# A change to a kernel

A Trainium2 kernel in raw Bass. Each change is traced through the code before it is run; then its result is given, and at the end why.

## The inputs

From the reference program:

~~~python
D_MODEL = 1024
BATCH = 1
SEQ = 512
DEPTH = 1
N_MIXERS = 2
HEAD_DIM = 64
MIX_WIDTH = 3 * D_MODEL // 4
MEM_WIDTH = D_MODEL - MIX_WIDTH
MEM_HEADS = 4
MEM_HEAD_DIM = MEM_WIDTH // MEM_HEADS
MEM_TOKENS = 256
RWKV_HEADS = MIX_WIDTH // HEAD_DIM
DECAY_LORA = 64
ICLR_LORA = 64
GATE_LORA = 128
RWKV_COLS = 3 * MIX_WIDTH + DECAY_LORA + ICLR_LORA + GATE_LORA
RWKV_IN = RWKV_COLS + MEM_WIDTH
DIFF_HEADS = MIX_WIDTH // (2 * HEAD_DIM)
DIFF_IN = 3 * MIX_WIDTH + MEM_WIDTH
D_FF = 4 * D_MODEL
N_RWKV_LAYERS = (DEPTH + N_MIXERS - 1) // N_MIXERS
N_DIFF_LAYERS = DEPTH // N_MIXERS
Q_BLOCK = 128
RMS_EPS = 1e-6
GN_EPS = 64e-5
DEPTH_2 = 2
FOX_HEADS = 8
NSA_HEADS = 8
NSA_KV_GROUPS = 2
NSA_GROUP_SIZE = NSA_HEADS // NSA_KV_GROUPS
CMP_BLOCK = 32
CMP_STRIDE = 16
SLC_BLOCK = 64
N_SELECT = 16
WINDOW = 512
POOL_WINDOWS = (2, 4, 8, 16)
POOL_GROUP = D_MODEL // len(POOL_WINDOWS)
FFN_HIDDEN = -(-8 * D_MODEL // (3 * 256)) * 256
NEG_INF = -1e30
BIG = 1e30
def setup_inputs(seed=0):
    out = dict(first_inputs(seed))
    for name, value in second_inputs(seed + 1).items():
        if name != "x":
            out[name + "_2"] = value
    return out
def setup_inputs(seed=0):
    import zlib
    import numpy as np
    out = dict(_drawn_inputs(seed))
    spreads = {}
    factors = {'mem_norm_g': 8.0,
     'mem_q_norm_g': 8.0,
     'mem_k_norm_g': 8.0,
     'rw_w2': 16.469,
     'rw_a0': 12.544,
     'rw_lnx_b': 44.094,
     'norm_ffn_g': 3.296,
     'rw_k_k': 37.716,
     'rw_k_a': 8.0,
     'rw_lnx_g': 8.0,
     'nsa_cmp_pe_2': 17.749,
     'norm_g_2': 4.953,
     'fox_b_f_2': 4.501,
     'pool_scale_2': 7.909}
    for name, (base, spread) in spreads.items():
        noise = np.random.default_rng([zlib.crc32(name.encode()), seed]).standard_normal(out[name].shape)
        drawn = base * np.exp(spread * noise) if base else spread * noise
        out[name] = jnp.asarray(drawn.astype(out[name].dtype))
    for name, factor in factors.items():
        out[name] = (out[name] * factor).astype(out[name].dtype)
    return out
~~~

## The kernel

This version passes the check below. Parts that the changes do not touch are left out, as marked.

~~~python
from collections import namedtuple
from contextlib import ExitStack
from itertools import product as pairs_of
import concourse.bass as bass
from concourse import mybir
F32 = mybir.dt.float32
F32R = mybir.dt.float32r
ALU = mybir.AluOpType
ACT = mybir.ActivationFunctionType
AX = mybir.AxisListType
P = 128
T = 512
D = 1024
KT = D // P
TT = T // P
M = 256
HD = 64
# ... lines 18 to 22 left out
RING = 2
AHEAD = 2 * RING
PW = 256
# ... lines 26 to 38 left out
    at, out = 0, {}
# ... lines 40 to 46 left out
class Kernel:
    def __init__(self, nc, ctx, ins, out):
        self.nc, self.ins, self.out = nc, ins, out
        self.n_blocks, self.given_back = 0, []
        def sb(name, shape):
# ... lines 52 to 57 stand in the diff
        self.ident = sb("identity", [P, P])
        self.ones = sb("ones", [P, P])
        self.head_ones = sb("head_ones", [P, P])
# ... lines 61 to 64 left out
        self.ps = ctx.enter_context(nc.psum_tensor("psum", [P, 8, BANK], F32))
        self.panel_landed = [ctx.enter_context(nc.semaphore(f"panel_landed_{s}")) for s in range(RING)]
        self.panel_high, self.panel_low, self.panel_used = (
# ... lines 68 to 83 left out
        ins, self.phases, self.first_panel = self.ins, [], {}
# ... lines 85 to 115 left out
        self.n_panels = sum(x[1] for x in self.phases)
# ... lines 117 to 127 left out
    def load_panels(self, sp, until):
        until = min(until, self.n_panels)
        start = 0
        for name, n, view, kind in self.phases:
            lo, hi = max(self.loaded, start), min(until, start + n)
            g0, start = start, start + n
            def load(i, j, g0=g0, view=view, kind=kind):
                slot, g = (g0 + j) % RING, g0 + j
                src, kt, width = view(i, j) if kind == "chunks" else view(4 * i + j)
                if not isinstance(i, int) or g + 4 * i >= RING:
                    sp.wait_ge(self.panel_low, 4 * i + (g - RING + 1))
# ... lines 139 to 156 left out
    def split_high(self, act, g0, i, j):
        g = g0 + j
        if isinstance(i, int) and g + 4 * i >= self.n_panels:
            return
        slot, n = g % RING, self.panel_columns(g + 4 * i if isinstance(i, int) else g)
        if not isinstance(i, int) or g + 4 * i >= RING:
            act.wait_ge(self.panel_used, 4 * i + (g - RING + 1))
        act.wait_ge(self.panel_landed[slot], 32 * i + 16 * (g // RING + 1))
        if isinstance(i, int) and g + 4 * i in self.two_part:
            act.wait_ge(self.second_landed[self.two_part.index(g + 4 * i)], 16)
        act.copy(self.w_hi[:, slot, 0:n], self.ring[:, slot, 0:n]).then_inc(self.panel_high, 1)
    def split_low(self, dve, g0, i, j):
        g = g0 + j
        if isinstance(i, int) and g + 4 * i >= self.n_panels:
            return
        slot, n = g % RING, self.panel_columns(g + 4 * i if isinstance(i, int) else g)
        dve.wait_ge(self.panel_high, 4 * i + (g + 1))
        dve.tensor_tensor(self.w_lo[:, slot, 0:n], self.ring[:, slot, 0:n], self.w_hi[:, slot, 0:n],
                          ALU.subtract).then_inc(self.panel_low, 1)
# ... lines 176 to 199 left out
    def sb(self, name, shape, dtype=F32):
        return self.ctx.enter_context(self.k.nc.sbuf_tensor(f"{self.name}_{name}", shape, dtype))
# ... lines 202 to 211 left out
    for at in range(done, n):
# ... lines 213 to 215 left out
class Steps:
    def __init__(self, f, name, steps):
        self.sem, self.n, self.at = f.sem(name), len(steps), {s: i for i, s in enumerate(steps)}
        self.next = 0
    def begin(self, eng):
        eng.sem_inc(self.sem, self.n)
# ... lines 222 to 226 left out
    def wait(self, eng, name, rnd, back=0):
        eng.wait_ge(self.sem, self.n * rnd + (self.n * (1 - back) + self.at[name] + 1))
# ... lines 229 to 282 left out
        at, size = self.next_place, 4
# ... lines 284 to 307 left out
def front(k, t, block, scan):
    nc, ps, ins, f, slab = k.nc, k.ps, k.ins, t.f, t.slab
# ... lines 310 to 314 left out
    heads, scale = 4, HD ** -0.5
# ... lines 316 to 337 left out
    scored, topped, negated, exped, inverted, weighed, turned, copied, mixed, placed = sems(
# ... lines 339 to 341 left out
    def group_done(eng, s):
        if s % 2:
            eng.wait_ge(k.panel_used, s // 2 + 1)
        else:
            eng.wait_ge(made, s // 2 + 1)
# ... lines 347 to 406 left out
    def _(act):
# ... lines 408 to 411 left out
        def token_root(i, tile, junk, landed, col, squared, logged, rooted):
            act.wait_ge(landed, 16)
            here = t.sums[:, col:col + 1]
# ... lines 415 to 440 left out
        for s, (kind, b) in enumerate(groups):
# ... lines 442 to 500 left out
            if s in scores_at:
# ... lines 502 to 505 left out
                for q in range(TT):
                    act.activation(t.probs[:, q, :], ps[:, 4 + q // 2, (q % 2) * M:(q % 2 + 1) * M], ACT.Exp,
                                   bias=top[:, h, q:q + 1], scale=scale, accum_out=total[:, h, q:q + 1]).then_inc(exped, 1)
# ... lines 509 to 517 left out
    def _(dve):
# ... lines 519 to 542 left out
        for s, (kind, b) in enumerate(groups):
# ... lines 544 to 547 left out
            if s in moved:
                c = moved.index(s)
                z, here = t.z[:, c % 2, :], slab[:, b, :]
# ... lines 551 to 728 left out
    nc, ps, f, slab, lw, rate = k.nc, k.ps, t.f, t.slab, t.lw, t.rate
# ... lines 730 to 1138 left out
class Close:
# ... lines 1140 to 1176 left out
        ps, slab, lw, state = self.k.ps, self.slab, self.lw, self.state
# ... lines 1178 to 1253 left out
    def root(self, act, p):
# ... lines 1255 to 1257 left out
        here = self.rstd[:, p % 2, :]
        act.activation(here, self.k.ps[:, 6 + p % 2, :], ACT.Ln, bias=self.k.eps[:, 1:2]).then_inc(self.logged, 1)
        act.wait_ge(self.logged, p + 1)
        act.activation(here, here, ACT.Exp, scale=-0.5).then_inc(self.rooted, 1)
    def dve(self, dve):
        ps, slab, rate, state = self.k.ps, self.slab, self.rate, self.state
# ... lines 1264 to 1271 left out
        def scale(i):
            p = self.order[i]
            dve.wait_ge(self.rooted, i + 1)
            dve.scalar_tensor_tensor(slab[:, SLAB_K + p, :], ps[:, i, :], self.gain[:, p:p + 1], self.rstd[:, i % 2, :],
                                     ALU.mult, ALU.mult).then_inc(self.scaled, 1)
# ... lines 1277 to 1327 left out
    def halves(self, b, at=slice(None)):
# ... lines 1329 to 1388 left out
HALF = T // 2
# ... lines 1390 to 1467 left out
    def split_high(self, act, u):
        if u is None:
            return
        pos, j = self.units[u]
        act.wait_ge(*self.used(u - 4))
        if self.is_seven(pos) and j in (1, 2):
            act.wait_ge(self.summed, 4 * self.nth[pos] + 2 * j)
        else:
            self.landed(act, pos)
        for source, high, low in self.parts(u):
            last = act.copy(high, source)
        last.then_inc(self.k.panel_high if self.is_last(u) else self.high, 1)
    def split_low(self, dve, u):
        if u is None:
            return
        pos, j = self.units[u]
        if self.is_last(u):
            dve.wait_ge(self.k.panel_high, self.g0 + pos + 1)
        else:
            dve.wait_ge(self.high, self.ordinal(u) + 1)
        for source, high, low in self.parts(u):
            last = dve.tensor_tensor(low, source, high, ALU.subtract)
        last.then_inc(self.k.panel_low if self.is_last(u) else self.low, 1)
# ... lines 1491 to 1498 left out
        at = (self.base + 2 * self.first[pos] + 2 * (i // per)) % 8 * 2 * PW + i % per * PW + m * P
        return [w[:, at:at + P] for w in self.flat]
    def bank(self, pos, n, width=HALF):
# ... lines 1502 to 1613 left out
    def split_high(self, act, q, n, to, *ready):
        lo, hi = self.groups(q)[n]
        for wait in ready:
            act.wait_ge(*wait)
        if hi > 4:
            act.wait_ge(self.turned, 4 * q + hi - 4)
        if lo == 0:
            act.copy(self.aside[:, 0, q, :], self.tile(q)[:, 0, :])
            lo = 1
        act.copy(to[:, lo - 1:hi - 1, :], self.tile(q)[:, lo:hi, :]).then_inc(self.high, 1)
    def split_low(self, dve, q, n, to, to_high):
        lo, hi = self.groups(q)[n]
        dve.wait_ge(self.high, self.first(q) + n + 1)
        if lo == 0:
            dve.tensor_tensor(self.aside[:, 1, q, :], self.tile(q)[:, 0, :], self.aside[:, 0, q, :], ALU.subtract)
            lo = 1
        dve.tensor_tensor(to[:, lo - 1:hi - 1, :], self.tile(q)[:, lo:hi, :], to_high[:, lo - 1:hi - 1, :],
                          ALU.subtract).then_inc(self.low, 1)
# ... lines 1632 to 1634 left out
class Middle(Banks):
    def __init__(self, k, f, mix, mix_at, attention_from, attention_to):
# ... lines 1637 to 1643 left out
        self.quads, at = place("quads", [P, 2, 4, HALF], F32, mix_at)
        self.part, at = place("part", [P, T], F32, at)
        self.sums, at = place("sums", [P, 3, 4, P], F32, at)
        if at > attention_from:
            raise ValueError(f"the feed-forward layer's tiles end at {at}, the mixes' at {attention_from}")
        x, at = [], attention_from
        for q in range(KT // 2):
            here, at = place(f"x_{q}", [P, 2, 7, HALF], F32R, at)
# ... lines 1652 to 1655 left out
        odd_hi, at = place("hidden_high_odd", [P, KT, T], F32R, at)
        odd_lo, at = place("hidden_low_odd", [P, KT, T], F32R, at)
# ... lines 1658 to 1660 left out
        even_lo, at = place("hidden_low_even", [P, KT, T], F32R, at_lo)
# ... lines 1662 to 1666 left out
        self.op_hi, at = place("operand_high", [P, KT, T], F32R, attention_to)
        self.op_lo, at = place("operand_low", [P, KT, T], F32R, at)
        self.by_token, at = place("rstd_by_token", [P, TT], F32, at)
        self.total, at = place("square_total", [P, T], F32, -(-at // 32) * 32)
# ... lines 1671 to 1698 left out
    def halves(self, b, at=slice(None)):
# ... lines 1700 to 1708 left out
class FirstOutput:
# ... lines 1710 to 1737 left out
    def act(self, act):
        k, sums, stream, turner = self.k, self.sums, self.stream, self.turner
        for i in range(KT // 2):
            to = self.t.x_hi[i]
# ... lines 1742 to 1769 left out
    def dve(self, dve):
        k, sums, stream, turner = self.k, self.sums, self.stream, self.turner
        for i in range(KT // 2):
            to, to_high = self.t.x_lo[i], self.t.x_hi[i]
# ... lines 1774 to 1795 left out
    def emit(self, block):
        @block.tensor
        def _(pe):
            self.pe(pe)
        @block.scalar
        def _(act):
            self.act(act)
        @block.vector
        def _(dve):
            self.dve(dve)
        @block.gpsimd
        def _(pool):
            self.pool(pool)
# ... lines 1809 to 1817 left out
class FeedForward:
# ... lines 1819 to 1822 left out
        self.last = len(FFN) - 1
        self.after = stream.g0 + len(FFN)
# ... lines 1825 to 1830 left out
        at = 2 * (p % CHUNK)
# ... lines 1832 to 1834 left out
    def pe(self, pe):
# ... lines 1836 to 1877 left out
        outs = 2 * stream.nth[self.last] + 2
# ... lines 1879 to 1902 left out
    def hidden_high(self, act, pos):
        p = FFN[pos][1]
        if p >= 2 * CHUNK:
            act.wait_ge(self.k.panel_used, self.stream.g0 + FFN.index(("out", p // CHUNK - 2, CHUNK - 1)) + 1)
# ... lines 1907 to 1909 left out
    def act(self, act):
        k, stream, sums = self.k, self.stream, self.sums
        for pos in range(len(FFN) + 1):
            here, before = self.kind(pos), self.kind(pos - 1)
            if pos == 3:
                act.wait_ge(sums.counted, 1)
                act.activation(k.rstd[:], k.ps[:, 7, :], ACT.Ln, bias=k.eps[:, 0:1], scale=1.0 / D).then_inc(sums.logged, 1)
# ... lines 1917 to 1971 left out
    def take(self, dve, pos):
        k, n, (_, c, o) = self.k, self.stream.nth[pos], FFN[pos]
        for m in range(2):
# ... lines 1975 to 1980 left out
            dve.tensor_tensor(self.t.part[:], self.stream.bank(pos, m, T), k.rstd[:], ALU.mult).then_inc(self.freed, 1)
            dve.wait_ge(self.freed, 2 * n + m + 1)
            x = k.xT[:, 2 * o + m, :]
            dve.tensor_tensor(x, x, self.t.part[:], ALU.add).then_inc(self.added, 1)
            if c == CHUNKS - 1 and pos == self.last:
                self.next_x.low_of(dve, 2 * o + m)
    def dve(self, dve):
        k, stream, sums = self.k, self.stream, self.sums
        for pos in range(len(FFN)):
            here, before, after = (self.kind(n) for n in (pos, pos - 1, pos + 1))
# ... lines 1991 to 2039 left out
    def emit(self, block):
        @block.tensor
        def _(pe):
            self.pe(pe)
        @block.scalar
        def _(act):
            self.act(act)
        @block.vector
        def _(dve):
            self.dve(dve)
        @block.gpsimd
        def _(pool):
            for pos in range(2, CHUNK + 1):
                self.stream.sum_quarters(pool, pos)
ATTN_IN = ("cmp", "opens", "doubles", "fq0", "fq1", "fk0", "fk1", "nq0", "nq1", "fv0", "fv1", "tokens")
def attn_project(k, t, block, a, x, mid_done, ahead):
    ps, ins, g0, heads, f = k.ps, k.ins, k.first_panel["attn_in"], t.mix, t.f
    n_panels = len(ATTN_IN)
# ... lines 2058 to 2099 left out
    def group_done(eng, s):
        n, m = groups[s]
        if m or ATTN_IN[n] == "opens":
            eng.wait_ge(k.panel_used, g0 + n + 1)
        else:
            eng.wait_ge(made, n + 1 - sum(name == "opens" for name in ATTN_IN[:n]))
# ... lines 2106 to 2142 left out
    def _(pe):
        def columns(bank, w, m, width, first=False):
# ... lines 2145 to 2165 left out
        for s, (n, m) in enumerate(groups):
# ... lines 2167 to 2179 left out
            if s == last_values:
                cmp.back(pe, 0)
                pe.wait_ge(cmp.floored, 5)
                pe.wait_ge(*freed(n_panels - 3))
                ahead.scores(pe, 0, (0, 1, 2))
            if s == last_values + 1:
                cmp.back(pe, 1)
                pe.wait_ge(*freed(n_panels - 2))
# ... lines 2188 to 2190 left out
            last.then_inc(k.panel_used if m or name == "opens" else made, 1)
# ... lines 2192 to 2216 left out
    def _(act):
        k.split_high(act, g0, 0, 2)
        act.wait_ge(x.counted, 2)
        act.activation(k.rstd[:], ps[:, 7, :], ACT.Ln, bias=k.eps[:, 0:1], scale=1.0 / D).then_inc(x.logged, 1)
        act.wait_ge(x.logged, 1)
        act.activation(k.rstd[:], k.rstd[:], ACT.Exp, scale=-0.5).then_inc(x.rooted, 1)
        act.activation(t.by_token[:], ps[:, 6, 0:TT], ACT.Ln, bias=k.eps[:, 0:1], scale=1.0 / D).then_inc(token_logged, 1)
# ... lines 2224 to 2227 left out
        for s, (n, m) in enumerate(groups):
            name = ATTN_IN[n]
            if name in tokens_kind:
                bank = ps[:, 2 * pair(n) + m, :].rearrange("p (t c) -> p t c", t=2)
                group_done(act, s)
                for i in range(2):
                    tile = 2 * m + i
                    by = t.by_token[:, tile:tile + 1]
                    if name == "tokens":
                        act.mul(a.vs[:, tile, :], bank[:, i, 0:P], by)
                        last = act.mul(a.vw[:, tile, :], bank[:, i, P:PW], by)
                    else:
                        c = PW * int(name[2])
                        last = act.mul(a.fv[:, tile, c:c + PW], bank[:, i, :], by)
# ... lines 2242 to 2248 stand in the diff
                for rows, to in parts_of(s)[0]:
                    act.copy(to, raw_of(s)[rows]).then_inc(high, 1)
            if name == "opens":
                act.wait_ge(landed, 16)
                act.wait_ge(opened, 1)
                act.activation(u, u, ACT.Identity, bias=a.b_f[:]).then_inc(biased, 1)
# ... lines 2255 to 2259 left out
                act.activation(soft, soft, ACT.Ln, bias=k.eps[0:FOX_H, 3:4]).then_inc(softened, 1)
# ... lines 2261 to 2276 left out
                cmp.copy(act, 1)
            if s == first_values + 1:
                cmp.exps(act, 0)
# ... lines 2280 to 2287 stand in the diff
        dve.wait_ge(x.rooted, 1)
        dve.wait_ge(cut, 2)
        dve.tensor_copy(a.pick[:], a.pick32[:]).then_inc(picked, 1)
        dve.tensor_scalar(a.steep[:], k.rstd[:], 0.0, None, ALU.mult).then_inc(steep_zero, 1)
        for s, (n, m) in enumerate(groups):
            name, bank = ATTN_IN[n], ps[:, 2 * pair(n) + m, :]
            if name not in tokens_kind:
# ... lines 2295 to 2297 left out
                elif name == "opens":
# ... lines 2299 to 2303 left out
                    at = 2 * int(name[2]) + m
                    last = dve.scalar_tensor_tensor(raw_of(s), bank, a.nq_scale[:, at:at + 1], k.rstd[:], ALU.mult, ALU.mult)
# ... lines 2306 to 2312 stand in the diff
                for g in range(GROUPS):
                    cmp.lower(dve, g)
                for g in range(GROUPS):
                    cmp.weigh(dve, g)
            if s in parted:
# ... lines 2318 to 2320 left out
                for rows, hi, to in parts_of(s)[1]:
                    dve.tensor_tensor(to, raw_of(s)[rows], hi, ALU.subtract).then_inc(low, 1)
# ... lines 2323 to 2345 left out
class Compressed:
# ... lines 2347 to 2349 left out
        self.lowest, self.total, self.weight = a.cmp_lowest, a.cmp_total, a.cmp_weight
# ... lines 2351 to 2354 left out
    def z(self, g):
        return self.room[:, 4 + g, :]
# ... lines 2357 to 2384 left out
    def exps(self, act, g):
        act.wait_ge(self.floored, 4 * g + 4)
        for h in range(self.heads):
            z = self.by_block(self.z(g))[:, :, h, :]
            last = act.activation(z, z, ACT.Exp, scale=-slope(self.heads * g + h))
        last.then_inc(self.exped, 1)
    def weigh(self, dve, g):
        total, weight = self.total[:, g], self.weight[:, g]
        dve.wait_ge(self.exped, g + 1)
        dve.tensor_reduce(total, self.by_block(self.z(g)), AX.X, ALU.add).then_inc(self.clamped, 1)
        dve.wait_ge(self.clamped, 3 * g + 1)
        dve.tensor_scalar(total, total, 1e-30, None, ALU.max).then_inc(self.clamped, 1)
        dve.wait_ge(self.clamped, 3 * g + 2)
        dve.reciprocal(weight, total).then_inc(self.clamped, 1)
        dve.wait_ge(self.clamped, 3 * g + 3)
        gate = self.a.gates[:, :, 3 * self.heads * g:3 * self.heads * (g + 1):3]
        dve.tensor_tensor(weight, weight, gate, ALU.mult).then_inc(self.weighted, 1)
    def scale(self, pool, g):
        z = self.by_block(self.z(g))
        pool.wait_ge(self.weighted, g + 1)
        pool.tensor_tensor(z, z, self.weight[:, g].unsqueeze(3).broadcast_to([P, TT, self.heads, 32]), ALU.mult).then_inc(self.scaled, 1)
# ... lines 2406 to 2419 left out
class TokenSteps:
    def __init__(self, k, a, heads, f):
        self.k, self.a, self.heads = k, a, heads
        self.cmp = Compressed(k, a, heads, f)
        self.steps = [("fox", i) for i in range(FOX_H // 2)]
        self.steps += [(kind, i) for i in range(NSA_H // 2) for kind in ("slc", "win")]
        self.n, self.slots = len(self.steps), 4
# ... lines 2427 to 2430 left out
        self.z_at = {3: 0, 2: 512, 0: 896, 1: 1024}
        self.w_at = {0: 0, 1: 512, 3: 896, 2: 1024}
# ... lines 2433 to 2445 stand in the diff
        return self.steps[s][0] != "slc"
    def heads_before(self, s):
        return sum(self.last_of_head(x) for x in range(s))
    def block_of(self, s):
        return self.steps[s][1] + (0 if self.steps[s][0] == "fox" else FOX_H // 2)
# ... lines 2451 to 2455 left out
    def scores(self, pe, s, which=range(5)):
        a, (kind, i) = self.a, self.steps[s]
        g = i // 2
        for bank in which:
# ... lines 2460 to 2473 left out
    def lower(self, dve, u):
        a, s, e, at = self.a, u // 2, u % 2, u % self.slots
        kind, h = self.steps[s][0], 2 * self.steps[s][1] + e
# ... lines 2477 to 2480 left out
        if s == self.steps.index(("slc", 0)):
            dve.wait_ge(self.masked, 4)
        for t in self.tiles[e]:
            bank, c = self.s_at[e][t]
# ... lines 2485 to 2491 stand in the diff
        if u >= self.slots:
            act.wait_ge(self.weighted, u - self.slots + 1)
# ... lines 2494 to 2500 stand in the diff
            last.then_inc(self.exped, 1)
    def weigh(self, dve, u):
        s, at = u // 2, u % self.slots
        (kind, i), weight = self.steps[s], self.weight[:, at, :]
        dve.wait_ge(self.exped, u + 1)
        if u >= self.slots:
            dve.wait_ge(self.scaled, u - self.slots + 1)
        if kind == "fox":
            dve.reciprocal(weight, self.total[:, at, :]).then_inc(self.weighted, 1)
        else:
            dve.reciprocal(weight, self.total[:, at, :]).then_inc(self.inverted, 1)
# ... lines 2512 to 2529 stand in the diff
        n = self.n_pieces * s + i
        for u in sorted({2 * s + e for e, _, _ in self.piece_parts[i]}):
            pe.wait_ge(self.scaled, u + 1)
            pe.wait_ge(self.scaled_a, u + 1)
            pe.wait_ge(self.scaled_v, u + 1)
        if n >= 2:
            pe.wait_ge(*self.copied(n - 2))
        for e, j, c in self.piece_parts[i]:
# ... lines 2538 to 2544 stand in the diff
        bank, to = self.k.ps[:, self.turn_bank + n % 2, :], self.w_T
        eng.wait_ge(self.turned, n + 1)
        if s:
            eng.wait_ge(self.mixed, s)
        if i == 2:
            bank, to = bank.rearrange("p (e c) -> p e c", e=2), to[:, :, self.w_at[2]:self.w_at[2] + 2 * P]
        else:
            c = self.w_at[self.piece_parts[i][0][1]]
            to = to[:, self.piece_parts[i][0][0], c:c + T]
        (eng.copy if i in self.by_act else eng.tensor_copy)(to, bank).then_inc(self.copied(n)[0], 1)
    def mix(self, pe, s):
        a, (kind, i) = self.a, self.steps[s]
# ... lines 2557 to 2562 left out
        outs = [self.k.ps[e * HD:(e + 1) * HD, self.out_bank, :] for e in range(2)]
        if kind == "slc":
            for e in range(2):
                v, w = self.cmp.values(2 * i + e)
                pe.matmul(outs[e], v, w, start=True, stop=False)
        for j in range(TT):
            for e in range(2):
                v = {"fox": a.fv[:, j, (2 * i + e) * HD:(2 * i + e + 1) * HD] if kind == "fox" else None,
                     "slc": a.vs[:, j, (i // 2) * HD:(i // 2 + 1) * HD], "win": a.vw[:, j, (i // 2) * HD:(i // 2 + 1) * HD]}[kind]
                last = pe.matmul(outs[e][:, j * P:T], v, self.w_T[:, e, self.w_at[j]:self.w_at[j] + T - j * P],
                                 start=kind == "fox" and j == 0, stop=kind != "slc" and j == TT - 1)
        last.then_inc(self.mixed, 1)
    def keep(self, dve, s):
# ... lines 2576 to 2582 stand in the diff
            pe.wait_ge(*values_ready)
            for s in range(self.n):
                for i in range(self.n_pieces):
                    self.turn(pe, s, i)
                if s + 2 < self.n:
                    self.scores(pe, s + 2)
# ... lines 2589 to 2598 stand in the diff
                    self.lower(dve, 2 * s + 2)
                    self.lower(dve, 2 * s + 3)
                    self.weigh(dve, 2 * s + 2)
                if s:
                    self.keep(dve, s - 1)
                self.copy_piece(dve, s, 1)
# ... lines 2605 to 2630 stand in the diff
            pool.memset(a.past[:], 0.0).then_inc(self.masked, 1)
            pool.wait_ge(self.masked, 1)
            pool.affine_select(out=a.past[:], in_=a.past[:], pattern=[[-1, T]], compare_op=ALU.is_ge, fill=BIG, base=T - P,
# ... lines 2634 to 2636 left out
            for u in range(2 * self.n):
                if u == 2:
                    pool.wait_ge(*values_ready)
# ... lines 2640 to 2644 left out
def attention_layer(k, mixed, mixed_at, mix):
# ... lines 2646 to 2648 left out
    with Phase(k, "attn_all") as g:
        attention_from = nc.sbuf_base
        a = Attention(g)
        with Phase(k, "compress") as c:
            a.add_early(nc, c, mixed_at)
            with Phase(k, "middle") as f:
                t = Middle(k, f, mixed, mixed_at, attention_from, nc.sbuf_base)
                with nc.Block() as block:
# ... lines 2657 to 2662 left out
                    stream = Stream(k, t, k.first_panel["ffn"], [(kinds[n[0]], KT) for n in FFN], t.sums)
                    turner = Turner(t, "turner", t.pair_tiles, t.x_aside, fine=(KT // 2 - 1,))
                    first = FirstOutput(k, t, mix, sums, ffn_gain, stream, turner)
                    first.emit(block)
                    x = NormOperand(t, "attn", norm_gain, t.mix[:, 0:2, :], t.next_total)
                    ffn = FeedForward(k, t, sums, first, stream, turner, x)
                    ffn.emit(block)
# ... lines 2670 to 2676 stand in the diff
    def __init__(self, k, f, base, heads):
        self.heads = heads
        super().__init__(f)
        self.k = k
        end = base
        def place(name, shape, dtype, offset=None):
# ... lines 2683 to 2686 left out
            if offset is None:
                offset, end = end, end + size
            return k.nc.alloc_sbuf_tensor_at(f"tail_{name}", shape, dtype, offset=offset), offset
# ... lines 2690 to 2694 left out
        self.mixed, _ = place("mixed", [P, KT, T], F32)
# ... lines 2696 to 2711 left out
        self.before, _ = place("band_before", [P, 4, 16], F32, at_sums + 4 * 8 * P)
# ... lines 2713 to 2728 left out
    def halves(self, b, at=slice(None)):
# ... lines 2730 to 2732 left out
class Project:
    def __init__(self, k, t, name, kts, x, gain, after):
        self.k, self.t, self.name, self.x, self.gain, self.after = k, t, name, x, gain, after
        self.chunks, at = [], 0
# ... lines 2737 to 2745 left out
    def split_high(self, act, j):
        if j < 4 * self.n:
            self.k.split_high(act, self.g0, 0, j)
        else:
            for u in (2 * (j - 4 * self.n), 2 * (j - 4 * self.n) + 1):
                self.after.split_high(act, u)
    def split_low(self, dve, j):
        if j < 4 * self.n:
            self.k.split_low(dve, self.g0, 0, j)
        else:
            for u in (2 * (j - 4 * self.n), 2 * (j - 4 * self.n) + 1):
                self.after.split_low(dve, u)
    def pe(self, pe):
        k, ps, n, x = self.k, self.k.ps, self.n, self.x
# ... lines 2760 to 2771 left out
        for i in range(3):
            slot = self.pair(i)
            self.t.claim(pe, slot, (self.squared, 2 * i + 2))
            for c, (k0, kn) in enumerate(self.chunks):
                for m in range(2):
                    last = columns(i, c, m, 2 * slot + m, whole, range(kn), i == m == 0)
                    if m:
                        last.then_inc(k.panel_used, 1)
# ... lines 2780 to 2783 left out
        for c in range(n - self.held):
# ... lines 2785 to 2787 left out
            last.then_inc(k.panel_used, 1)
        for h, at in enumerate(PARTS):
            for c in range(n - self.held, n):
                kn = self.chunks[c][1]
                for m in range(2):
# ... lines 2793 to 2798 left out
                    if h == LAST and m == 1:
                        last.then_inc(k.panel_used, 1)
# ... lines 2801 to 2803 left out
        at, t = PARTS[h], self.t
# ... lines 2805 to 2813 left out
    def act(self, act):
        k, t, n = self.k, self.t, self.n
        whole = slice(0, T)
        for i in range(3):
            for c in range(n):
                self.split_high(act, n * i + c + 2)
            for m in range(2):
                b = 2 * i + m
                if m:
                    act.wait_ge(k.panel_used, self.g0 + n * (i + 1))
# ... lines 2824 to 2832 left out
    def evict(self, act, h):
        at, k, t = PARTS[h], self.k, self.t
        for m in range(2):
            if h == LAST and m:
                act.wait_ge(k.panel_used, self.g0 + 4 * self.n)
# ... lines 2838 to 2842 left out
    def root(self, act, h):
        at, k, t = PARTS[h], self.k, self.t
        act.wait_ge(self.counted, h + 1)
        act.activation(t.post[:, at], k.ps[:, 7, at], ACT.Ln, bias=k.eps[:, 0:1], scale=1.0 / D).then_inc(self.logged, 1)
        act.wait_ge(self.logged, h + 1)
        act.activation(t.post[:, at], t.post[:, at], ACT.Exp, scale=-0.5).then_inc(self.rooted, 1)
    def late_high(self, act, which=slice(None)):
        for g in range(4 * self.n + 2 - self.held, 4 * self.n + 2)[which]:
            self.split_high(act, g)
    def late_low(self, dve, which=slice(None)):
# ... lines 2853 to 2870 left out
        at, t = PARTS[h], self.t
# ... lines 2872 to 2889 left out
    def emit(self, block):
        @block.tensor
        def _(pe):
            self.pe(pe)
        @block.scalar
        def _(act):
            self.act(act)
        @block.vector
        def _(dve):
            self.dve(dve)
class Intake:
    def __init__(self, k, t, name, before, gain=None):
        self.k, self.t, self.before, self.gain = k, t, before, gain
# ... lines 2903 to 2906 left out
        at, t = PARTS[h], self.t
# ... lines 2908 to 2911 left out
    def add_of(self, dve, h, j):
        at, x = PARTS[h], self.k.xT
        dve.wait_ge(self.parted, KT // 2 * h + j + 1)
        two = x[:, 2 * j:2 * j + 2, at]
        dve.tensor_tensor(two, two, self.t.mixed[:, 2 * j:2 * j + 2, at], ALU.add).then_inc(self.taken, 1)
    def wait_taken(self, eng, h, b):
        eng.wait_ge(self.taken, KT // 2 * h + b // 2 + 1)
    def low_of(self, dve, h, b):
        at, t = PARTS[h], self.t
# ... lines 2921 to 2923 left out
    def high_of(self, act, h, b):
        at, t = PARTS[h], self.t
        self.wait_taken(act, h, b)
        act.mul(t.operand(b, h)[0], self.k.xT[:, b, at], self.gain[:, b:b + 1]).then_inc(self.high, 1)
# ... lines 2928 to 2963 left out
class Differences:
# ... lines 2965 to 2967 left out
    def gain_pair(self, act, q):
# ... lines 2969 to 2971 left out
        for odd in range(2):
            b = 2 * q + odd
            act.mul(r[:, 2 * odd:2 * odd + 2, :].rearrange("p h t -> p (h t)"), self.t.k.xT[:, b, :], self.gain[:, b:b + 1]).then_inc(self.gained, 1)
# ... lines 2975 to 2983 left out
    def split_high(self, act, q):
        act.wait_ge(self.turned, 4 * q + 4)
        act.copy(self.t.x_hi[:, q, 4:8, :], self.t.pair_tiles[q % 2][:, 4:8, :]).then_inc(self.high, 1)
    def split_low(self, dve, q):
        dve.wait_ge(self.high, q + 1)
        dve.tensor_tensor(self.t.x_lo[:, q, 4:8, :], self.t.pair_tiles[q % 2][:, 4:8, :], self.t.x_hi[:, q, 4:8, :], ALU.subtract).then_inc(self.low, 1)
    def parted(self, pe, q):
        pe.wait_ge(self.low, q + 1)
class Gated:
# ... lines 2993 to 2995 left out
        self.name, self.g0, self.last = name, k.first_panel[name], len(GATED) - 1
# ... lines 2997 to 3014 left out
        at = 2 * (p % (2 * DOWN_CHUNK))
# ... lines 3016 to 3031 left out
        for h, at in enumerate(PARTS):
# ... lines 3033 to 3087 left out
        at = 2 * DOWN_CHUNK * (c % 2) + i
# ... lines 3089 to 3112 left out
    def end_pe(self, pe):
        k, stream, end, kn = self.k, self.stream, GATED_END, GATED_KTS[-1]
        def part(pos, o, h, i, m):
# ... lines 3116 to 3149 left out
        at = self.before_end()
        self.t.owners = [[(self.gathered, at + 8)], [(self.gathered, at + 10)], [(self.gathered, at + 12)]]
    def count(self, pe, h):
        at, t = PARTS[h], self.t
# ... lines 3154 to 3269 left out
        at = PARTS[h] if h is not None else slice(0, T)
# ... lines 3271 to 3279 left out
        at, k, t = PARTS[h], self.k, self.t
# ... lines 3281 to 3284 left out
    def late_high(self, act, which=slice(None)):
# ... lines 3286 to 3289 left out
    def late_low(self, dve, which=slice(None)):
# ... lines 3291 to 3420 left out
        at, o, m = PARTS[h] if h is not None else slice(0, T), b // 2, b % 2
# ... lines 3422 to 3427 left out
        block = self.t.mixed[:, b, at]
# ... lines 3429 to 3432 left out
        at = PARTS[h] if h is not None else slice(0, T)
# ... lines 3434 to 3449 left out
    def emit(self, block, before):
        x = self.x
        x.before = before
        @block.tensor
        def _(pe):
            self.pe(pe, x, before)
        @block.scalar
        def _(act):
            self.act(act, x, before)
        @block.vector
        def _(dve):
            self.dve(dve, x, before)
        @block.gpsimd
        def _(pool):
            self.pool(pool)
POOL_WINDOWS = (2, 4, 8, 16)
class PoolMixer:
    def __init__(self, k, t, before, gain, post_gain):
        self.k, self.t, self.before, self.gain, self.post_gain = k, t, before, gain, post_gain
        self.scale = k.col_b[:, ROW_B["pool_scale_2"]:ROW_B["pool_scale_2"] + KT]
# ... lines 3470 to 3497 left out
    def bands(self, block):
        k, t = self.k, self.t
        @block.gpsimd
        def _(pool):
# ... lines 3502 to 3507 left out
            for g, w in enumerate(POOL_WINDOWS):
                here = t.band[:, g]
# ... lines 3510 to 3535 left out
        at, t = PARTS[h], self.t
# ... lines 3537 to 3539 left out
        last = pe.matmul(self.k.ps[:, 7, at], self.k.ones[:], t.z_square(0, h), start=True, stop=True)
        last.then_inc(self.counted, 1)
    def root(self, act, h):
        at, k, t = PARTS[h], self.k, self.t
# ... lines 3544 to 3550 left out
        t, at = self.t, PARTS[h]
# ... lines 3552 to 3558 left out
    def channels(self, pe, h):
        k, t, ps = self.k, self.t, self.k.ps
        slots = [self.pair(n) for n in self.z_pairs[h]]
# ... lines 3562 to 3601 left out
        t, ps = self.t, self.k.ps
# ... lines 3603 to 3620 left out
        k, t, ps = self.k, self.t, self.k.ps
# ... lines 3622 to 3657 left out
    def emit(self, block):
        k, t, x, before = self.k, self.t, self.x, self.before
        @block.tensor
        def _(pe):
            pe.wait_ge(self.built, 3 * len(POOL_WINDOWS) + KT)
            for h in range(2):
                self.channels(pe, h)
                self.tokens(pe, h)
        @block.scalar
        def _(act):
            def square(h, b):
                x.wait_taken(act, h, b)
                at = PARTS[h]
                act.activation(t.token_square(b, h), k.xT[:, b, at], ACT.Square).then_inc(self.x_squared, 1)
            for b in range(KT):
                square(0, b)
                if b == 1:
                    before.evict(act, 1)
                if b == 5:
                    before.root(act, 1)
            before.late_high(act, slice(0, 1))
            self.root_tokens(act, 0)
            self.scale_first(act, 0)
            for half in range(2):
                for b in range(4 * half, 4 * half + 4):
                    square(1, b)
                self.evict(act, 0, range(4 * half, 4 * half + 4))
            before.late_high(act, slice(1, None))
            self.root_tokens(act, 1)
            self.scale_first(act, 1)
            self.root(act, 0)
            self.scale_second(act)
            self.evict(act, 1, (0, 1))
        @block.vector
        def _(dve):
            x.adds(dve, 0, lambda j: before.add(dve, 1) if j == 1 else None)
            self.sum_tokens(dve, 0)
            x.adds(dve, 1, lambda j: self.scale_second_early(dve) if j == 1 else None)
            self.sum_tokens(dve, 1)
            self.sum_y(dve, 0)
            before.late_low(dve)
def store_out(k, t, block, before):
    ps = k.ps
# ... lines 3701 to 3768 left out
        at = ROW_B["norm_g_2"] + (4 * layer + n) * KT
# ... lines 3770 to 3791 left out
def build(nc, ins, out):
    with ExitStack() as ctx:
        k = Kernel(nc, ctx, ins, out)
        k.output_stored = ctx.enter_context(nc.semaphore("output_stored"))
        with Phase(k, "mixer0") as mixer:
            base = nc.sbuf_base
            mixed = mixer.sb("mixed", [P, KT, T])
# ... lines 3799 to 3820 left out
~~~

## The check

Each version is built for the chip and then run in the instruction-level simulator with its race detector on. The run must end, and the outputs must be finite and agree with the reference within bounds. A version can fail by a data race, a semaphore race, a deadlock, NaN or inf, wrong values, a read of memory that it has not written, or a refusal by the build. The simulator fills memory that was never written with NaN and refuses most reads of bytes that still belong to an earlier tile.

## Change 1, to the kernel above

~~~diff
--- before.py
+++ after.py
@@ -52,6 +52,7 @@
             return ctx.enter_context(nc.sbuf_tensor(name, shape, F32))
         self.ring = sb("weight_ring", [P, RING, KT * PW])
         self.xT = sb("residual_T", [P, KT, T])
+        self.parts_at = -(-nc.sbuf_base // 32) * 32
         self.w_hi = ctx.enter_context(nc.sbuf_tensor("weight_high", [P, RING, KT * PW], F32R))
         self.w_lo = ctx.enter_context(nc.sbuf_tensor("weight_low", [P, RING, KT * PW], F32R))
         self.rstd = sb("rstd", [P, T])
@@ -2242,7 +2243,7 @@
                 last.then_inc(by_act, 1)
             else:
                 done_by_dve += 1
-            if n and (m or name == "opens") and n < n_panels - 1:
+            if n and (m or name == "opens") and n < n_panels - 2:
                 k.split_high(act, g0, 0, n + 2)
             if s in parted:
                 act.wait_ge(by_dve, done_by_dve)
@@ -2280,8 +2281,12 @@
                 cmp.exps(act, 1)
             if s == second_values + 1:
                 cmp.keep(act, 0)
+                ahead.exps(act, 0)
+                ahead.scale(act, 0)
             if s == last_values:
                 cmp.keep(act, 1)
+                ahead.exps(act, 1)
+                ahead.scale(act, 1)
     @block.vector
     def _(dve):
         k.split_low(dve, g0, 0, 2)
@@ -2306,7 +2311,7 @@
                 else:
                     last = dve.tensor_tensor(raw_of(s), bank, k.rstd[:], ALU.mult)
                 last.then_inc(by_dve, 1)
-            if n and (m or name == "opens") and n < n_panels - 1:
+            if n and (m or name == "opens") and n < n_panels - 2:
                 k.split_low(dve, g0, 0, n + 2)
             if s == first_values + 1:
                 dve.wait_ge(cut, 3)
@@ -2433,13 +2438,19 @@
         self.piece_parts = [[(0, 0, 0)], [(0, 1, 0), (0, 3, 384)], [(0, 2, 0), (1, 2, 256)], [(1, 0, 0)], [(1, 1, 0), (1, 3, 384)]]
         self.n_pieces, self.by_act = len(self.piece_parts), (0, 2, 4)
         self.out_bank, self.turn_bank = 7, 4
-        self.z, self.w_T = f.sb("z", [P, self.slots, 1280]), f.sb("w_T", [P, 2, 1280])
+        self.late_z, self.w_T = f.sb("z", [P, self.slots // 2, 1280]), f.sb("w_T", [P, 2, 1280])
+        lent = (k.first_panel["attn_in"] + len(ATTN_IN) - 2) % RING
+        self.early_z = [k.nc.alloc_sbuf_tensor_at(f"z_in_parts_{n}", [P, 1280], F32, offset=at + 4 * KT * PW * lent)
+                        for n, at in enumerate((k.parts_at, k.parts_at + 4 * RING * KT * PW))]
         a.add_tables(f)
         self.top, self.total, self.weight = (f.sb(s, [P, self.slots, TT]) for s in ("top", "total", "weight"))
         self.scored, self.lowered, self.exped, self.weighted, self.scaled, self.scaled_a, self.scaled_v, self.turned, self.mixed, self.kept, \
             self.inverted, self.masked, self.copied_a, self.copied_v = (
                 f.sem(s) for s in ("scored", "lowered", "exped", "weighted", "scaled", "scaled_a", "scaled_v", "turned", "mixed", "kept",
                                    "inverted", "masked", "copied_a", "copied_v"))
+    def z(self, u):
+        at = u % self.slots
+        return self.early_z[at][:] if at < 2 else self.late_z[:, at - 2, :]
     def first_of_head(self, s):
         return self.steps[s][0] != "win"
     def last_of_head(self, s):
@@ -2485,7 +2496,7 @@
             n = (t + 1) * P
             bias, by = (a.past[:, T - n:T], 1.0) if kind == "fox" else (a.dist[:, T - n:T], slope(h))
             dve.wait_ge(self.scored, 5 * s + [(e, t) in x for x in self.score_banks].index(True) + 1)
-            dve.tensor_tensor_reduce(self.z[:, at, self.z_at[t]:self.z_at[t] + n], self.k.ps[:, bank, c:c + n], bias, by, 3e38,
+            dve.tensor_tensor_reduce(self.z(u)[:, self.z_at[t]:self.z_at[t] + n], self.k.ps[:, bank, c:c + n], bias, by, 3e38,
                                      ALU.add, ALU.min, self.top[:, at, t:t + 1]).then_inc(self.lowered, 1)
     def exps(self, act, u, which=range(TT)):
         at = u % self.slots
@@ -2494,7 +2505,7 @@
         for i in which:
             t = self.tiles[u % 2][i]
             act.wait_ge(self.lowered, TT * u + i + 1)
-            here = self.z[:, at, self.z_at[t]:self.z_at[t] + (t + 1) * P]
+            here = self.z(u)[:, self.z_at[t]:self.z_at[t] + (t + 1) * P]
             last = act.activation(here, here, ACT.Exp, bias=self.top[:, at, t:t + 1],
                                   scale=-1.0, accum_out=self.total[:, at, t:t + 1])
         if TT - 1 in which:
@@ -2512,18 +2523,18 @@
             dve.wait_ge(self.inverted, u + 1 - FOX_H)
             gate = self.a.gates[:, :, 3 * (2 * i + u % 2) + ("cmp", "slc", "win").index(kind)]
             dve.tensor_tensor(weight, weight, gate, ALU.mult).then_inc(self.weighted, 1)
-        part = self.z[:, at, self.z_at[2]:self.z_at[2] + 3 * P]
+        part = self.z(u)[:, self.z_at[2]:self.z_at[2] + 3 * P]
         dve.wait_ge(self.weighted, u + 1)
         dve.tensor_scalar(part, part, weight[:, 2:3], None, ALU.mult).then_inc(self.scaled_v, 1)
     def scale(self, act, u):
         at, c = u % self.slots, self.z_at[TT - 1]
         act.wait_ge(self.weighted, u + 1)
-        act.mul(self.z[:, at, c:c + T], self.z[:, at, c:c + T], self.weight[:, at, TT - 1:TT]).then_inc(self.scaled_a, 1)
+        act.mul(self.z(u)[:, c:c + T], self.z(u)[:, c:c + T], self.weight[:, at, TT - 1:TT]).then_inc(self.scaled_a, 1)
     def scale_short(self, pool, u):
         at = u % self.slots
         pool.wait_ge(self.weighted, u + 1)
         for t in range(2):
-            here = self.z[:, at, self.z_at[t]:self.z_at[t] + (t + 1) * P]
+            here = self.z(u)[:, self.z_at[t]:self.z_at[t] + (t + 1) * P]
             last = pool.tensor_scalar(here, here, self.weight[:, at, t:t + 1], None, ALU.mult)
         last.then_inc(self.scaled, 1)
     def turn(self, pe, s, i):
@@ -2538,7 +2549,7 @@
             for t in range(j, TT):
                 at = self.z_at[t] + j * P
                 last = pe.transpose(self.k.ps[:, self.turn_bank + n % 2, c + (t - j) * P:c + (t - j + 1) * P],
-                                    self.z[:, (2 * s + e) % self.slots, at:at + P], self.k.ident[:])
+                                    self.z(2 * s + e)[:, at:at + P], self.k.ident[:])
         last.then_inc(self.turned, 1)
     def copy_piece(self, eng, s, i):
         n = self.n_pieces * s + i
@@ -2576,7 +2587,7 @@
         if self.last_of_head(s):
             dve.wait_ge(self.mixed, s + 1)
             dve.tensor_copy(self.heads[:, self.block_of(s), :], self.k.ps[:, self.out_bank, :]).then_inc(self.kept, 1)
-    def emit(self, block, projected, values_ready):
+    def emit(self, block, values_ready):
         @block.tensor
         def _(pe):
             self.scores(pe, 1)
@@ -2589,10 +2600,9 @@
                 self.mix(pe, s)
         @block.vector
         def _(dve):
-            dve.wait_ge(*projected)
             self.lower(dve, 0)
+            self.weigh(dve, 0)
             self.lower(dve, 1)
-            self.weigh(dve, 0)
             self.weigh(dve, 1)
             for s in range(self.n):
                 if s + 1 < self.n:
@@ -2605,26 +2615,29 @@
                 if s + 1 < self.n:
                     self.weigh(dve, 2 * s + 3)
                 self.copy_piece(dve, s, 3)
+                if s + 2 == self.n:
+                    self.k.split_low(dve, self.k.first_panel["attn_out"], 0, 0)
             self.keep(dve, self.n - 1)
         @block.scalar
         def _(act):
-            self.exps(act, 0)
-            self.exps(act, 1)
-            self.scale(act, 0)
-            self.scale(act, 1)
             for s in range(self.n):
                 if s + 1 < self.n:
                     self.exps(act, 2 * s + 2)
-                    self.exps(act, 2 * s + 3, range(2))
+                    if s:
+                        self.exps(act, 2 * s + 3, range(2))
                 self.copy_piece(act, s, 0)
                 if s + 1 < self.n:
-                    self.exps(act, 2 * s + 3, range(2, TT))
+                    self.exps(act, 2 * s + 3, range(2, TT) if s else range(2))
                 self.copy_piece(act, s, 2)
                 if s + 1 < self.n:
+                    if s == 0:
+                        self.exps(act, 2 * s + 3, range(2, TT))
                     self.scale(act, 2 * s + 2)
                 self.copy_piece(act, s, 4)
                 if s + 1 < self.n:
                     self.scale(act, 2 * s + 3)
+                if s + 2 == self.n:
+                    self.k.split_high(act, self.k.first_panel["attn_out"], 0, 0)
         @block.gpsimd
         def _(pool):
             a = self.a
@@ -2670,7 +2683,7 @@
                     with Phase(k, "attn") as g2:
                         steps = TokenSteps(k, a, mixed, g2)
                         values_ready = attn_project(k, t, block, a, x, [(ffn.added, KT * CHUNKS)], steps)
-                        steps.emit(block, (k.panel_used, k.first_panel["attn_in"] + len(ATTN_IN)), values_ready)
+                        steps.emit(block, values_ready)
 PARTS = (slice(0, T // 2), slice(T // 2, T))
 LAST = len(PARTS) - 1
 class Tail(Banks):
~~~

### Trace

1. The diff, in order.
 - `parts_at` records the SBUF byte where `w_hi` starts.
 - In `attn_project`, the ACT and DVE splits of panel `n + 2` now stop one earlier (`n < n_panels - 2`).
 - ACT gains `ahead.exps`/`ahead.scale` for units 0 and 1, at `second_values + 1` and `last_values`.
 - `z` becomes `late_z` (2 slots) plus `early_z` (2 tensors over one ring slot of `w_hi` and `w_lo`), reached by `z(u)`.
 - `lower`, `exps`, `weigh`, `scale`, `scale_short` and `turn` use `z(u)`.
 - `emit` loses the `projected` wait, reorders DVE's first units, reorders ACT's trip 0, and splits panel 0 of `attn_out` at `s + 2 == self.n`.

2. Addresses. A ring slot holds KT*PW = 2048 floats = 8192 bytes, and `w_hi` holds 2 slots = 16384 bytes. `early_z[0]` is at `parts_at + 8192*lent`. `early_z[1]` is 16384 bytes further on, in the `w_lo` allocated directly after `w_hi`. Each z is 1280*4 = 5120 bytes, under 8192. `parts_at` is rounded to 32 and the ring size is a multiple of 32, so both bases agree. In-slot bounds hold: z_at[1] + 256 = 1280.

3. Which panel owns the lent slot? `ATTN_IN` has 12 names, so lent = (g0+10)%2, the slot of panel 10 (fv1). Panel 11 (tokens) is in the other slot. The next tenant is panel 12, `attn_out` panel 0. The old guard n<11 split panel 12 at n = 10. The new one ends at n = 9, which splits 11. No panel split in this loop now writes the lent slot after panel 10.

4. Can DVE `lower(0)` overwrite parts that PE still reads? `lower` has `dve.wait_ge(self.scored, 5 * s + ... + 1)`. The first scores of step 0, `(0, 1, 2)`, are issued at `s == last_values`, behind `freed(n_panels - 3)`. The names and `freed` indices put `last_values` at the tokens panel, after panel 10's matmuls. The Trainium skill states that matmuls complete in program order, so `scored` covers the readers of panel 10. DVE's `split_low` reads of panel 10 precede on its queue and were signalled by `panel_low`. Closed.

5. The removed `projected` wait demanded panel_used = g0+12. What else did it order? It held back every DVE z write until all projections ended. Units 0 and 1 now write `early_z`. Unit 2 writes `late_z[0]`: s=1, so scored must reach at least 6. `self.scores(pe, 1)` stands in `emit`, after the whole PE projection stream. `late_z` is therefore still written only after the last projection matmul. `w_T` is written after `turned`, later still. This closes even if those bytes overlay a projection operand.

6. `top`, `total` and `weight` of units 0 and 1 are now written earlier, and they sit 2*5120 = 10240 bytes lower in the phase. Do they overlay live projection operands? `place`, `Phase` and the body of `add_tables` are left out. The pool's `memset(a.past)` has no projection wait at the head of its emit block, which suggests that table area does not depend on `projected`. The exact base cannot be formed; this remains a risk, not a finding.

7. Does ACT block at `second_values + 1`? `exps(act, 0)` needs lowered = 4, from DVE, which needs PE's early scores. ACT has already evicted panel 10's second group earlier in that trip, so `freed(n_panels - 2)` can also be met. `cmp.keep(act, 0)` already waits there for PE's `cmp.back(pe, 0)` at `last_values`. DVE has no split at n = 10 or 11 needing a later ACT action. DVE then runs `lower(0)` and `weigh(0)`, which needs exped 1, then weighted 1 frees `scale(act, 0)`. With the old order, `lower(1)` would have stood before `weigh(0)`; the new order avoids making ACT wait for those scores.

8. ACT at `last_values` takes its token group, `keep(1)`, then `exps(1)` with lowered = 8. The remaining scores are visibly prepared at PE's `last_values + 1`, behind `cmp.back(pe, 1)` and panel 10's banks. `keep(0)` came before ACT's new waits. `weigh(1)` gives weighted 2 and `scale(act, 1)` ends. ACT's last token group follows. No cycle appears in the printed lines; the DVE tail and the exact score-bank layout are left out.

9. Trip s=0 of emit. ACT runs exps(2), copy 0, exps(3) first two tiles, copy 2, exps(3) rest, scale(2), copy 4, scale(3). DVE runs lower(2), lower(3), weigh(2), copy 1, weigh(3), copy 3. `weigh(3)` needs exped 4, which follows ACT's copy 2, which needs turned 3. Of the copies, PE piece 2 needs only copy 0 from two pieces back. Piece 3 needs DVE's copy 1, which precedes `weigh(3)`. `range(2)` and `range(2, TT)` both run once, so unit 3's counts stay whole. Middle trips such as s=5 keep the old order.

10. Slot reuse. `z(4)` is slot 0 again, with the same `u % self.slots` mapping as before. `turn` reads `z(2*s+e)`: s=10 reads units 20 and 21, the two early tiles, and s=11 reads units 22 and 23, the late ones. Step count is 4+8 = 12.

11. The late split at s=10. ACT reaches it after `copy_piece(act, 10, 4)`, which waits turned = 5*10+4+1 = 55. All transposes of units 20 and 21 are then complete, so writing `w_hi` over unit 20 is safe. Is DVE's split safe? Its own copy 3 shows only turned = 54, while piece 4 of unit 21 still reads the `w_lo` bytes. But `split_low` waits `panel_high >= g+1`, raised by ACT after turned 55. That closes it.

12. Progress there: ACT's `scale(23)` needs weighted 24, from `weigh(23)`, which DVE issues before copy 3 and the split. The split's `panel_used` target is g-1 = g0+11, met long ago. Its landed wait needs a load gated by `panel_low` g0+11, also met. `Project.act` starts at j=2, so panel 0 must be split beforehand, and it still is once on each engine. Panel 1's split is in left-out lines. ACT's printed emit ends without it, so no later panel precedes panel 0 there.

13. Operands. z stays F32 for PE transposes, ACT, DVE and pool, all in SBUF with 128 partitions. Each range is fully written by `lower` before `exps` reads it. Space in the phase shrinks by 10240 bytes.

14. Weighing. The riskiest new access is `split_low` over unit 21, closed by `dve.wait_ge(self.panel_high, ...)` behind turned 55. The early z writes are closed by `scored`. What remains open is the unseen placement of the small statistics tiles, where a race would be the likely fault. The forecast is a pass.

Verdict before the run: it passes the check (chance of passing: 75 in 100).

### Result

The version failed with a data race.

~~~text
RaceCondition: Single-core race (core 0)
WRITE(attn_past) without proper synchronization with prior op READ(middle_operand_low_5774) which is PE instruction #5827, but this WRITE is only synchronized with PE instructions through #5792.
Prior Instruction I-10015 :  PE Matmult out=[dt.float32@psum_set+512:[[4096, 128], [1, 512]]] in=[dt.float32r@middle_operand_low_5774_set+1536:[[4096, 128], [1, 512]], dt.float32r@weight_high_set+2944:[[4096, 128], [1, 128]]] start_tensor_calc=False stop_tensor_calc=False tile_size=(128, 128) tile_position=(0, 0) 
Current Instruction I-12977 :  PL Memset out=[dt.float32@attn_past_set:[[512, 128], [1, 512]]] mode=Const constant=0  update:S[attn_masked]++1
~~~

## Trying a fix

The `memset` of `attn_past` overtakes PE #5827, a matmul reading `operand_low` at element 1536, block 3. The pool is synchronized with PE only through #5792. Its weight offset is 2944 = 2048 + 3*256 + 128, panel half `m` = 1 in ring slot 1. The change shrank `z` from four units to two, 2*1280*4 = 10240 bytes. `a.add_tables(f)` runs after it, so its tables, likely `past` among them, slid down by that amount onto `op_lo`. Step 6 counted the slide, but took the unguarded `memset` as reassurance; it was safe only at the old address. The statistics tiles slid too. A repair must restore that distance. Waiting for all projections before the `memset` would at best delay unit 0's lowering again, and at the `memset`'s present place it would hang, since PE's `cmp.back(pe, 0)` stands before the last panel and waits for Pool's `cmp.scale` behind the `memset`; so the room for four units is kept instead.

~~~diff
--- before.py
+++ after.py
@@ -2439,5 +2439,5 @@
         self.n_pieces, self.by_act = len(self.piece_parts), (0, 2, 4)
         self.out_bank, self.turn_bank = 7, 4
-        self.late_z, self.w_T = f.sb("z", [P, self.slots // 2, 1280]), f.sb("w_T", [P, 2, 1280])
+        self.late_z, self.w_T = f.sb("z", [P, self.slots, 1280]), f.sb("w_T", [P, 2, 1280])
         lent = (k.first_panel["attn_in"] + len(ATTN_IN) - 2) % RING
         self.early_z = [k.nc.alloc_sbuf_tensor_at(f"z_in_parts_{n}", [P, 1280], F32, offset=at + 4 * KT * PW * lent)
~~~

`w_T`, the tables and `top`, `total`, `weight` return to their addresses of the passing version, where the unguarded `memset` was clean. `early_z` stays in the lent slots and the early softmax stays. The phase takes 10240 bytes more than the failing version, a total that fitted before. Two units of `late_z` stay unused. The remaining risk is a fault hidden behind this one: an early statistics write, or a wait cycle in left-out lines. A pass is likelier. Chance of passing: 80 in 100.

The patched version passed the check.

The pass confirms that the smaller `z` exposed the `memset`; the patched version was not run on a chip. The patch cures the overlap by placement and adds no wait. It keeps the early softmax and gives up the 10240 bytes saved, with two units of `late_z` unused. The try's "must restore that distance" is too strong: a pool wait for the readers of those bytes, with the `memset` moved behind Pool's `cmp.scale` calls, would order the `memset` as well. Unit 0's lowering reads `a.past`, but the wait that ties it to the `memset`, and so the delay that the try names, stands in left-out lines. Against the last projection matmuls the `memset` still has no guard but its address.

## Why change 1 failed

The race check's rule decides the case: in SBUF, a compute engine's WRITE needs synchronization with another engine's prior READ of the same bytes, or must lie on other bytes. Before the change the `memset` had no projection wait in its emit block either; its address alone protected it, likely past the operand's end. The removed `projected` wait was DVE's and never ordered it.

A chip could be harmed: the Trainium skill's overview calls unsynced concurrent access to the same memory a real hazard, and the memset could zero operand values before PE reads them.

The trace in hindsight. Step 6 went wrong in its inference, not in its arithmetic. An absent wait does not show that an area is independent of the projections; where nothing earlier on that engine orders its write after them either, nothing but the address protects it.

The printed shapes gave the warning. z plus `w_T` fell from 30720 to 20480 bytes, while `op_hi` plus `op_lo` take 32768 from `attention_to`, and `a.add_tables(f)` comes directly after `w_T`. The base of the phase and the order of the tables stand in left-out lines, so the shapes alone do not give the exact overlap.

Step 5 followed what the removed `projected` wait had ordered, but that wait sat on DVE only, and the pool's writes lay outside the question. Step 13 recorded "shrinks by 10240 bytes" without asking which tiles slid down. Step 14 named the small statistics tiles as the open race, leaving out `a.past`, which step 6 had mentioned. Steps 7 and 8 state evictions and score placement more firmly than printed lines allow. The counts 54, 55 and g0+11 hold.

To carry over. When a change resizes, adds, removes or moves a tile in an address-ordered allocation, list every tile whose address changes. For each, check that its first writes, on whichever engine, are ordered after the earlier reads and writes of any tensor that shares those bytes.
